# A change to a kernel

A Trainium2 kernel in raw Bass. Each change is traced through the code before it is run; then its result is given, and at the end why.

## The inputs

From the reference program:

~~~python
D_MODEL = 1024
BATCH = 1
SEQ = 512
DEPTH = 1
DEC_BATCH = 1
DEC_SEQ = 64
PAST_LEN = 512
CHUNK = 64
HEAD_DIM = 64
SWA_HEADS = 8
SWA_KV_HEADS = 2
SWA_GROUP = SWA_HEADS // SWA_KV_HEADS
WINDOW = 128
WINDOW_CHUNKS = WINDOW // CHUNK
SB_HEADS = 8
SB_BLOCK = 128
N_BUCKETS = 32
MAX_DISTANCE = 128
D_FF = 4 * D_MODEL
EPS = 1e-6
NEG_INF = -1e30
SWA_Q = SWA_HEADS * HEAD_DIM
SWA_KV = SWA_KV_HEADS * HEAD_DIM
SB_W = SB_HEADS * HEAD_DIM
D_IN = SWA_Q + 2 * SWA_KV + 3 * SB_W + 2 * D_MODEL
SPLITS = (SWA_Q, SWA_Q + SWA_KV, SWA_Q + 2 * SWA_KV, SWA_Q + 2 * SWA_KV + SB_W,
          SWA_Q + 2 * SWA_KV + 2 * SB_W, SWA_Q + 2 * SWA_KV + 3 * SB_W)
kernel_name = "streaming_swa_sink_stickbreak_hybrid_step"
_drawn_inputs = setup_inputs
def setup_inputs(seed: int = 0) -> dict:
    key = jax.random.key(seed)
    ks = jax.random.split(key, 20)
    f = jnp.float32
    def nrm(k, shape, scale):
        return jax.random.normal(k, shape, f) * scale
    swa_cache = min(WINDOW, PAST_LEN)
    return {
        "x_prompt": nrm(ks[0], (BATCH, SEQ, D_MODEL), 1.0),
        "x_sample": nrm(ks[1], (DEC_BATCH, DEC_SEQ, D_MODEL), 1.0),
        "cache_swa_k": nrm(ks[2], (DEPTH, DEC_BATCH, swa_cache, SWA_KV_HEADS, HEAD_DIM), 1.0),
        "cache_swa_v": nrm(ks[3], (DEPTH, DEC_BATCH, swa_cache, SWA_KV_HEADS, HEAD_DIM), 1.0),
        "cache_sb_k": nrm(ks[4], (DEPTH, DEC_BATCH, PAST_LEN, SB_HEADS, HEAD_DIM), 1.0),
        "cache_sb_v": nrm(ks[5], (DEPTH, DEC_BATCH, PAST_LEN, SB_HEADS, HEAD_DIM), 1.0),
        "rel_bias_table": nrm(ks[6], (N_BUCKETS, SWA_HEADS), 0.1),
        "g_norm1": 1.0 + nrm(ks[7], (DEPTH, D_MODEL), 0.05),
        "w_in": nrm(ks[8], (DEPTH, D_MODEL, D_IN), D_MODEL ** -0.5),
        "swa_sinks": nrm(ks[9], (DEPTH, SWA_HEADS), 0.5),
        "w_proj_a": nrm(ks[10], (DEPTH, SWA_Q, D_MODEL), SWA_Q ** -0.5),
        "w_proj_b": nrm(ks[11], (DEPTH, SB_W, D_MODEL), SB_W ** -0.5),
        "w_out": nrm(ks[12], (DEPTH, D_MODEL, D_MODEL), D_MODEL ** -0.5),
        "g_norm2": 1.0 + nrm(ks[13], (DEPTH, D_MODEL), 0.05),
        "w_up": nrm(ks[14], (DEPTH, D_MODEL, D_FF), D_MODEL ** -0.5),
        "w_down": nrm(ks[15], (DEPTH, D_FF, D_MODEL), D_FF ** -0.5),
        "g_final": 1.0 + nrm(ks[16], (D_MODEL,), 0.05),
    }
def setup_inputs(seed=0):
    import zlib
    import numpy as np
    out = dict(_drawn_inputs(seed))
    spreads = {}
    factors = {'cache_sb_k': 2.857, 'rel_bias_table': 8.0, 'swa_sinks': 8.0}
    for name, (base, spread) in spreads.items():
        noise = np.random.default_rng([zlib.crc32(name.encode()), seed]).standard_normal(out[name].shape)
        drawn = base * np.exp(spread * noise) if base else spread * noise
        out[name] = __import__('jax').numpy.asarray(drawn.astype(out[name].dtype))
    for name, factor in factors.items():
        out[name] = (out[name] * factor).astype(out[name].dtype)
    return out
~~~

## The kernel

This version passes the check below. Parts that the changes do not touch are left out, as marked.

~~~python
from contextlib import ExitStack
import numpy as np
import concourse.bass as bass
from concourse import mybir
F32 = mybir.dt.float32
F32R = mybir.dt.float32r
BF16 = mybir.dt.bfloat16
I32 = mybir.dt.int32
ALU = mybir.AluOpType
ACT = mybir.ActivationFunctionType
P = 128
D = 1024
KT = D // P
SEQ, NEW = 512, 64
TOK = SEQ + NEW
HALF = TOK // 2
TT = SEQ // P
PAST, WIN, CH = 512, 128, 64
HD, SBH, SWH, KVH = 64, 8, 8, 2
FF = 4 * D
EPS = 1e-6
SCALE = HD ** -0.5
NEG = -1e30
SIGN = -2 ** 31
QKV = 18
QA, KA, VA, QB, KB, VB = 0, 4, 5, 6, 10, 14
GATES = QKV * P
NB, RELS = 32, 384
BODIES = 28
SBW = 1408
KEYS = SEQ + WIN + NEW
def width(t):
    return P if t < TT else NEW
def build(nc, x_prompt, x_sample, cache_swa_k, cache_swa_v, cache_sb_k, cache_sb_v, rel_table, g1, w_in, sinks,
          w_pa, w_pb, w_out, g2, w_up, w_down, gf, consts, onehot, y_prompt, y_sample, p_swa_k, p_swa_v,
          p_sb_k, p_sb_v, s_swa_k, s_swa_v, s_sb_k, s_sb_v):
    with ExitStack() as ctx:
        def sem(name):
            return ctx.enter_context(nc.semaphore(name))
        base = -(-nc.sbuf_base // 64) * 64
        def at(name, shape, dt, off):
            return nc.alloc_sbuf_tensor_at(name, shape, dt, offset=base + off)
        top = [0]
        def keep(name, shape, dt=F32):
            size = int(np.prod(shape[1:])) * (2 if dt == BF16 else 4)
            t = at(name, shape, dt, top[0])
            top[0] += -(-size // 32) * 32
            return t
        w_hi = keep("w_hi", [P, 4, KT, P], F32R)
        w_lo = keep("w_lo", [P, 4, KT, P], F32R)
        raw = keep("raw", [P, 2, KT, 2 * P])
# ... lines 52 to 56 left out
        ident = keep("ident", [P, P])
        suffix = keep("suffix", [P, P], F32R)
        neg_ones = keep("neg_ones", [P, P], F32R)
        ident_b = keep("ident_b", [P, P], BF16)
        mask2 = keep("mask2", [P, 2 * P], BF16)
        smask = keep("smask", [P, 4 * NEW], BF16)
        gcol = keep("gcol", [P, 2 * KT])
        qscale = keep("qscale", [P, QKV])
        nsink = keep("nsink", [P, SWH])
        ones1 = keep("ones1", [P, 1])
        ss = keep("ss", [P, 8])
        rtok = keep("rtok", [P, 8])
        mx = keep("mx", [P, 2, 2])
        negm = keep("negm", [P, 2, 2])
        snk = keep("snk", [P, 2, 2])
        den = keep("den", [P, 2, 2])
        rden = keep("rden", [P, 2, 2])
        wk = top[0]
        def work(name, shape, off, dt=F32):
            return at(name, shape, dt, wk + off)
# ... lines 77 to 102 left out
        frow = work("frow", [SWH, RELS], 94976)
        oneh = work("oneh", [NB, RELS], 97024)
        table = work("table", [NB, SWH], 99072)
        x_rows = work("x_rows", [P, TT + 1, D], 61952)
        junk = work("junk", [P, D], 82432)
        rrep = work("rrep", [P, TT + 1, P], 86528)
        cst = work("cst", [P, 448], 89088)
        grow = work("grow", [2 * KT, P], 99200)
        mg = work("mg", [P, 2, 2, TOK], 0)
        h_hi = work("h_hi", [P, KT, TOK], 0, F32R)
        h_lo = work("h_lo", [P, KT, TOK], 18432, F32R)
        sq_sum = work("sq_sum", [P, TOK], 36864)
        sq = work("sq", [P, 2, TOK], 39168)
# ... lines 116 to 120 left out
        pan = ctx.enter_context(nc.psum_tensor("pan", [P, 2, 2, 512], F32))
        att = ctx.enter_context(nc.psum_tensor("att", [P, 4, 512], F32))
        x_spill = nc.dram_tensor("x_spill", [P, KT, TOK], F32, kind="Internal").ap()
        toep = nc.dram_tensor("toep", [SWH, P, RELS], F32, kind="Internal").ap()
        raw_in = [sem("raw_in0"), sem("raw_in1")]
        w_hi_ready, w_lo_ready = sem("w_hi_ready"), sem("w_lo_ready")
        tile_out = sem("tile_out")
        tile_taken = sem("tile_taken")
        x_in = [sem(f"x_in{t}") for t in range(TT + 1)]
        const_in = sem("const_in")
        consts_ready = sem("consts_ready")
        gcol_out, gcol_ready = sem("gcol_out"), sem("gcol_ready")
        xT_out, xT_ready, h_hi_ready, h_ready = sem("xT_out"), sem("xT_ready"), sem("h_hi_ready"), sem("h_ready")
        ss_ready, ss_out, mean_ready, root_ready, rtok_ready = sem("ss_ready"), sem("ss_out"), sem("mean_ready"), sem("root_ready"), sem("rtok_ready")
        rrep_ready, rms_out, rms_ready = sem("rrep_ready"), sem("rms_out"), sem("rms_ready")
        spilled = sem("spilled")
        frow_out, frow_ready, toep_out, bias_in = sem("frow_out"), sem("frow_ready"), sem("toep_out"), sem("bias_in")
# ... lines 138 to 147 left out
        gate_ready, ma_gated = sem("gate_ready"), sem("ma_gated")
        mf_ready, m_hi_ready, m_ready = sem("mf_ready"), sem("m_hi_ready"), sem("m_ready")
        x_back = sem("x_back")
        sq_ready, sq_added, h2_hi_ready, h2_ready = sem("sq_ready"), sem("sq_added"), sem("h2_hi_ready"), sem("h2_ready")
        uf_ready, u_hi_ready, u_ready = sem("uf_ready"), sem("u_hi_ready"), sem("u_ready")
        xo_out, xo_ready, gf_in, y_ready_v, y_ready_a = sem("xo_out"), sem("xo_ready"), sem("gf_in"), sem("y_ready_v"), sem("y_ready_a")
        zero_ready = sem("zero_ready")
        stored = sem("stored")
        def sw_cols(t):
            return slice(0, WIN + NEW) if t == TT else slice(P, 2 * P) if t == 0 else slice(0, 2 * P)
        def proj_tile(n):
            return 4 * (n // 4) + 2 * (n % 2) + (n // 2) % 2
        def halves(ap):
            return ap.rearrange("p (h t) -> p h t", h=2)
        def pan_out(buf):
            return pan[:, buf, :, 0:HALF]
        def att_wide(pair):
            return att[:, 2 * pair:2 * pair + 2, :].rearrange("p b n -> p (b n)")[:, 0:TOK]
        def first_panel(b):
            return b * 4 + 2
        def slot4(j):
            return (j + 2) % 4
        BANK = {"A": 0, "B": 512, "C": 1024}
        PROMPT_W = {"A": 512, "B": 512, "C": 384}
        SAMPLE_W = {"A": 512, "B": 512, "C": 256}
        PROMPT_KB = {0: (0, 0, 0, 512), 1: (2, 1024, 128, 384), 2: (1, 512, 256, 256), 3: (1, 768, 256, 256)}
        SAMPLE_KB = {0: (0, 0), 1: (0, 256), 2: (1, 512), 3: (1, 768), 4: (2, 1024)}
        PROMPT_ORDER, SAMPLE_ORDER = "BCA", "CBA"
        SW_ORDER = [TT, 0, 1, 2, 3]
        block = ctx.enter_context(nc.Block())
        @block.sync
        def _(sp_):
            def load(slot, d, view, free):
                if free is not None:
                    sp_.wait_ge(w_lo_ready, free)
                for h in range(2):
                    sp_.dma_start(raw[:, slot, 4 * h:4 * h + 4, :], view(h)).then_inc(raw_in[slot], 16)
            def wide(w, c):
                v = w.rearrange("(k p) n -> p k n", p=P)
                return lambda h: v[:, 4 * h:4 * h + 4, bass.ts(c, 256)]
            def proj(w, c):
                v = w.rearrange("(k p) n -> p k n", p=P)
                return lambda h: v[:, :, c * 512 + 256 * h:c * 512 + 256 * h + 256]
            for t in range(TT):
                sp_.dma_start(x_rows[:, t, :], x_prompt[t * P:(t + 1) * P, :]).then_inc(x_in[t], 16)
            sp_.dma_start(x_rows[0:NEW, TT, :], x_sample).then_inc(x_in[TT], 16)
            load(0, 0, wide(w_in, 0), None)
            load(1, 1, wide(w_in, 1), None)
            load(0, 2, wide(w_in, 2), 2)
            sp_.dma_start(ckaR[:], cache_swa_k).then_inc(ca_in, 16)
            sp_.wait_ge(frow_ready, 1)
            sp_.dma_start(toep, frow[:].unsqueeze(1).to_broadcast([SWH, P, RELS])).then_inc(toep_out, 16)
            sp_.wait_ge(toep_out, 16)
            sp_.wait_ge(h_ready, KT)
            sp_.wait_ge(ss_ready, TT + 1)
            sp_.dma_start(bias[:], bass.AP(toep.tensor, P - 1, [[RELS - 1, P], [P * RELS, SWH], [1, 2 * P]])).then_inc(bias_in, 16)
            sp_.wait_ge(rms_ready, 1)
            sp_.dma_start(vaR[:, TT, :], cache_swa_v).then_inc(ca_in, 16)
# ... lines 206 to 257 left out
        def _(pool):
            def split(slot, rs, j, ready):
                pool.wait_ge(w_hi_ready, ready)
                nc.gpsimd.tensor_tensor(w_lo[:, slot, :, :], raw[:, rs, :, j * P:(j + 1) * P],
                                        w_hi[:, slot, :, :].bitcast(F32), ALU.subtract).then_inc(w_lo_ready, 1)
            split(0, 0, 0, 1)
            split(1, 0, 1, 2)
            with pool.Fori(0, 7) as b:
                for j in range(4):
                    split(slot4(j), 1 - j // 2, j % 2, first_panel(b) + j + 1)
            with pool.Fori(7, 9) as b:
                for j in range(4):
                    split(slot4(j), 1 - j // 2, j % 2, first_panel(b) + j + 1)
                    pool.wait_ge(gate_ready, (b - 7) * 4 + j + 1)
                    nc.gpsimd.tensor_tensor(m_a[:, (b - 7) * 4 + j, :], m_a[:, (b - 7) * 4 + j, :],
                                            gate[:, (b - 7) * 4 + j, :], ALU.mult).then_inc(ma_gated, 1)
            with pool.Fori(9, BODIES) as b:
                for j in range(4):
                    split(slot4(j), 1 - j // 2, j % 2, first_panel(b) + j + 1)
        @block.scalar
        def _(act):
            def round_w(panel, j, loads):
                act.wait_ge(raw_in[1 - j // 2], loads * 32)
                act.wait_ge(tile_out, 2 * panel - 6)
                nc.scalar.activation(w_hi[:, slot4(j), :, :], raw[:, 1 - j // 2, :, (j % 2) * P:(j % 2 + 1) * P],
                                     ACT.Copy).then_inc(w_hi_ready, 1)
            def round_at(n):
                act.wait_ge(raw_in[n // 2 % 2], (n // 4 + 1) * 32)
                act.wait_ge(tile_out, 2 * n - 6)
                nc.scalar.activation(w_hi[:, n % 4, :, :], raw[:, n // 2 % 2, :, (n % 2) * P:(n % 2 + 1) * P], ACT.Copy).then_inc(w_hi_ready, 1)
            def round_next(b, j):
                round_w(first_panel(b) + 4 + j, j, b + 2 + (j // 2))
            act.dma_start(table[:], rel_table).then_inc(const_in, 16)
            act.dma_start(oneh[:], onehot).then_inc(const_in, 16)
            act.dma_start(cst[:], consts).then_inc(const_in, 16)
            act.dma_start(grow[0:KT, :], g1.rearrange("(k p) -> k p", p=P)).then_inc(const_in, 16)
            act.dma_start(grow[KT:2 * KT, :], g2.rearrange("(k p) -> k p", p=P)).then_inc(const_in, 16)
            act.dma_start(nsink[:], sinks.unsqueeze(0).to_broadcast([P, SWH])).then_inc(const_in, 16)
            act.wait_ge(frow_out, 1)
            nc.scalar.activation(frow[:], att[0:SWH, 3, 0:RELS], ACT.Copy).then_inc(frow_ready, 1)
            act.wait_ge(zero_ready, 1)
            for t in range(TT + 1):
                n = width(t)
                act.wait_ge(x_in[t], 16)
                if t:
                    act.wait_ge(ss_ready, t)
                nc.scalar.activation(junk[0:n, :], x_rows[0:n, t, :], ACT.Square, accum_out=ss[0:n, t:t + 1]).then_inc(ss_ready, 1)
            act.wait_ge(raw_in[0], 32)
            for j in range(2):
                nc.scalar.activation(w_hi[:, j, :, :], raw[:, 0, :, j * P:(j + 1) * P], ACT.Copy).then_inc(w_hi_ready, 1)
            act.wait_ge(gcol_ready, 1)
            for k in range(KT):
                act.wait_ge(xT_ready, k + 1)
                nc.scalar.activation(a_hi[:, k, :], xT[:, k, :], ACT.Copy, scale=gcol[:, k:k + 1]).then_inc(h_hi_ready, 1)
            act.wait_ge(mean_ready, 1)
            nc.scalar.activation(rtok[:, 0:TT + 1], ss[:, 0:TT + 1], ACT.Sqrt).then_inc(root_ready, 1)
            act.preload_act_table_set("natural_log_exp_and_others")
            act.wait_ge(raw_in[1], 32)
            for j in range(2):
                nc.scalar.activation(w_hi[:, 2 + j, :, :], raw[:, 1, :, j * P:(j + 1) * P], ACT.Copy).then_inc(w_hi_ready, 1)
            for n in range(4, 11):
                round_at(n)
            for i in range(2):
                for q in range(2):
                    def g(n):
                        return i * 10 + (5 * q + n)
                    def exps(n):
                        w, r = width(SW_ORDER[n]), (5 * q + n) % 2
                        ks = sw_cols(SW_ORDER[n])
                        act.wait_ge(snk_ready, g(n) + 1)
                        for e in range(2):
                            nc.scalar.activation(s_sw[0:w, r, e, ks], s_sw[0:w, r, e, ks], ACT.Exp, bias=negm[0:w, r, e:e + 1],
                                                 accum_out=den[0:w, r, e:e + 1])
                        nc.scalar.activation(snk[0:w, r, :], snk[0:w, r, :], ACT.Exp).then_inc(exp_ready, 1)
                    def take_pT(n):
                        t, r = SW_ORDER[n], (5 * q + n) % 2
                        act.wait_ge(pT_out, g(n) + 1)
                        if t == TT:
                            for kb, kn in ((0, P), (1, NEW)):
                                last = nc.scalar.activation(pT[0:kn, r, 2 * kb:2 * kb + 2, 0:NEW],
                                                            att[0:kn, 2, kb * 256:kb * 256 + 256].rearrange("p (e n) -> p e n", e=2)[:, :, 0:NEW], ACT.Copy)
                        else:
                            lo = 256 if t == 0 else 0
                            last = nc.scalar.activation(pT[:, r, lo // P:, :].rearrange("p a n -> p (a n)"), att[:, 2, lo:], ACT.Copy)
                        last.then_inc(pT_ready, 1)
# ... lines 343 to 357 left out
            for j in range(4):
                act.wait_ge(ckT_out, j + 1)
                nc.scalar.activation(cKT[:, j, :], att[:, 2 + j % 2, :], ACT.Copy).then_inc(ckT_ready, 1)
            round_at(21)
            for t in range(TT + 1):
# ... lines 363 to 365 left out
            def sb_logs(u, order, wid):
                for n, bank in enumerate(order):
                    cs = slice(BANK[bank], BANK[bank] + wid[bank])
                    act.wait_ge(nabs_ready, u * 3 + n + 1)
                    nc.scalar.activation(sp[:, cs], sp[:, cs], ACT.Exp).then_inc(e_ready, 1)
                    if n:
                        ln(u, n - 1, order, wid)
                ln(u, 2, order, wid)
            def ln(u, n, order, wid):
                cs = slice(BANK[order[n]], BANK[order[n]] + wid[order[n]])
                act.wait_ge(e_ready, u * 3 + n + 1)
                nc.scalar.activation(sp[:, cs], sp[:, cs], ACT.Ln, bias=1.0).then_inc(l_ready, 1)
            def sb_weights(u, order, wid):
                for n, bank in enumerate(order):
                    act.wait_ge(tail_out, u * 3 + n + 1)
                    nc.scalar.activation(sp[:, BANK[bank]:BANK[bank] + wid[bank]], att[:, BANK[bank] // 512, 0:wid[bank]],
                                         ACT.Exp).then_inc(a_ready, 1)
# ... lines 383 to 390 left out
            def sigmoids(i):
                for j in range(4):
                    act.wait_ge(tile_taken, 2 * (first_panel(i + 5) + j) + 2)
                    gt = gate[:, (i % 2) * 4 + j, :]
                    nc.scalar.activation(gt, gt, ACT.Sigmoid).then_inc(gate_ready, 1)
            def sb_pair(i, with_gates):
                for q in range(2):
                    u = i * 2 + (2 + q)
                    sb_logs(u, PROMPT_ORDER, PROMPT_W)
                    round_next(i + 5, 2 * q)
                    if q == 0 and with_gates:
                        sigmoids(i - 1)
                        act.preload_act_table_set("natural_log_exp_and_others")
                    sb_weights(u, PROMPT_ORDER, PROMPT_W)
                    round_next(i + 5, 2 * q + 1)
                    act.wait_ge(sbo_out, u + 1)
                    nc.scalar.activation(ob_hi[q * HD:(q + 1) * HD, i, 0:SEQ], att[0:HD, 3, :], ACT.Copy).then_inc(sbo_hi, 1)
# ... lines 408 to 411 left out
            for n in range(KT):
                act.wait_ge(mf_ready, n + 1)
                nc.scalar.activation(a_hi[:, proj_tile(n), :], mg[:, n % 2, 1, :], ACT.Copy).then_inc(m_hi_ready, 1)
                if n % 2:
                    round_next(9, n // 2)
            for n in range(KT):
                act.wait_ge(tile_taken, 2 * (first_panel(10) + n) + 2)
                nc.scalar.activation(h_hi[:, n, :], xT[:, n, :], ACT.Copy, scale=gcol[:, KT + n:KT + n + 1]).then_inc(h2_hi_ready, 1)
                act.wait_ge(sq_added, n + 1)
                nc.scalar.activation(sq[:, n % 2, :], xT[:, n, :], ACT.Square).then_inc(sq_ready, 1)
                round_next(10 + n // 4, n % 4)
            def root(n):
                act.wait_ge(mean_ready, n)
                nc.scalar.activation(rtok[:, 0:TT + 1], ss[:, 0:TT + 1], ACT.Sqrt).then_inc(root_ready, 1)
            def up_body(c, i, norm=False):
                for j in range(4):
                    round_next(c * 4 + i + 12, j)
                    if norm and j == 0:
                        root(2)
                    act.wait_ge(uf_ready, c * 8 + i * 4 + (j + 1))
                    nc.scalar.activation(a_hi[:, i * 4 + j, :], up_f[:, j % 2, :], ACT.Copy).then_inc(u_hi_ready, 1)
            act.preload_act_table(ACT.Sqrt)
            up_body(0, 0, norm=True)
# ... lines 435 to 442 left out
            for n in range(KT):
# ... lines 444 to 446 left out
                if n >= 2:
                    act.wait_ge(sq_added, 10 + n)
                nc.scalar.activation(sq[:, n % 2, :], xT[:, n, :], ACT.Square).then_inc(sq_ready, 1)
            root(3)
            act.wait_ge(rtok_ready, 3)
            for t in (1, 3):
                nc.scalar.activation(x_out[:, t, :], x_out[:, t, :], ACT.Copy, scale=rtok[:, t:t + 1]).then_inc(y_ready_a, 1)
        @block.vector
        def _(dve):
            dve.wait_ge(const_in, 6 * 16)
            nc.vector.memset(ss[:], 1.0).then_inc(zero_ready, 1)
            nc.vector.tensor_copy(ident[:], cst[:, 0:P])
            nc.vector.memset(ones1[:], 1.0).then_inc(consts_ready, 1)
            nc.vector.tensor_copy(suffix[:], cst[:, P:2 * P])
            nc.vector.memset(neg_ones[:].bitcast(F32), -1.0)
            nc.vector.tensor_copy(ident_b[:], cst[:, 0:P])
            nc.vector.memset(mask2[:, 0:P], NEG)
            nc.vector.tensor_copy(mask2[:, P:2 * P], cst[:, 2 * P:3 * P])
            for h in range(4):
                nc.vector.tensor_copy(smask[:, h * NEW:(h + 1) * NEW], cst[:, 3 * P:3 * P + NEW])
            for first, last_, value in ((0, 4, SCALE), (4, 6, 1.0), (6, 10, SCALE), (10, QKV, 1.0)):
                nc.vector.memset(qscale[:, first:last_], value)
            nc.vector.tensor_scalar(nsink[:], nsink[:], -1.0, None, ALU.mult).then_inc(consts_ready, 1)
            dve.wait_ge(gcol_out, 1)
            nc.vector.tensor_copy(gcol[:], att[:, 2, 0:2 * KT]).then_inc(gcol_ready, 1)
            def h_low(k):
                dve.wait_ge(h_hi_ready, k + 1)
                dve.wait_ge(xT_ready, k + 1)
                nc.vector.scalar_tensor_tensor(out=a_lo[:, k, :], in0=xT[:, k, :], scalar=gcol[:, k:k + 1],
                                               in1=a_hi[:, k, :].bitcast(F32), op0=ALU.mult, op1=ALU.subtract).then_inc(h_ready, 1)
            dve.wait_ge(gcol_ready, 1)
            for k in range(KT):
                dve.wait_ge(xT_out, k + 1)
                nc.vector.tensor_copy(xT[:, k, :], att_wide(k % 2)).then_inc(xT_ready, 1)
                if k:
                    h_low(k - 1)
            h_low(KT - 1)
            def token_rms(n, spread=True):
                dve.wait_ge(root_ready, n)
                nc.vector.reciprocal(rtok[:, 0:TT + 1], rtok[:, 0:TT + 1]).then_inc(rtok_ready, 1)
                dve.wait_ge(rtok_ready, n)
                if spread:
                    out = (rrep, rrep2)[n - 1]
                    nc.vector.tensor_copy(out[:], rtok[:, 0:TT + 1].unsqueeze(2).to_broadcast([P, TT + 1, P])).then_inc(rrep_ready, 1)
                    dve.wait_ge(rms_out, n)
                    nc.vector.tensor_copy(rms[:], att_wide(0)).then_inc(rms_ready, 1)
                    dve.wait_ge(rms_ready, n)
            dve.wait_ge(ss_ready, TT + 1)
            nc.vector.tensor_scalar(ss[:, 0:TT + 1], ss[:, 0:TT + 1], 1.0 / D, EPS, ALU.mult, ALU.add).then_inc(mean_ready, 1)
            token_rms(1)
            def take_qkv(panel, tile, buf):
                dve.wait_ge(tile_out, 2 * panel + 2)
                nc.vector.scalar_tensor_tensor(out=halves(qkvT[:, tile, :]), in0=pan_out(buf), scalar=qscale_of(tile),
                                               in1=halves(rms[:]), op0=ALU.mult, op1=ALU.mult).then_inc(tile_taken, 2)
            def qscale_of(tile):
                return qscale[:, bass.ds(tile, 1)] if not isinstance(tile, int) else qscale[:, tile:tile + 1]
            for n in range(4):
# ... lines 504 to 529 left out
                    def g(n):
                        return i * 10 + (5 * q + n)
# ... lines 532 to 547 left out
                    def norm(n):
                        t, r = SW_ORDER[n], (5 * q + n) % 2
                        w, ks = width(t), sw_cols(t)
                        dve.wait_ge(exp_ready, g(n) + 1)
                        nc.vector.tensor_tensor(den[0:w, r, :], den[0:w, r, :], snk[0:w, r, :], ALU.add).then_inc(den_ready, 1)
                        dve.wait_ge(den_ready, g(n) + 1)
                        nc.vector.reciprocal(rden[0:w, r, :], den[0:w, r, :]).then_inc(rden_ready, 1)
                        dve.wait_ge(rden_ready, g(n) + 1)
                        for e in range(2):
                            last = nc.vector.tensor_scalar(s_sw[0:w, r, e, ks], s_sw[0:w, r, e, ks], rden[0:w, r, e:e + 1], None, ALU.mult)
                        last.then_inc(p_ready, 1)
                    def outputs(n):
                        w, c0 = width(SW_ORDER[n]), SW_ORDER[n] * P
                        dve.wait_ge(swo_out, g(n) + 1)
                        for e in range(2):
                            last = nc.vector.tensor_copy(oa_hi[e * HD:(e + 1) * HD, i * 2 + q, c0:c0 + w], att[0:HD, 3, e * P:e * P + w])
                        last.then_inc(swo_hi, 1)
                        dve.wait_ge(swo_hi, g(n) + 1)
                        for e in range(2):
                            cols = oa_hi[e * HD:(e + 1) * HD, i * 2 + q, c0:c0 + w]
                            last = nc.vector.tensor_tensor(oa_lo[e * HD:(e + 1) * HD, i * 2 + q, c0:c0 + w],
                                                           att[0:HD, 3, e * P:e * P + w], cols.bitcast(F32), ALU.subtract)
                        last.then_inc(swo_taken, 1)
                    def panel(j):
                        n = 7 + 4 * i + 2 * q + j
                        take_qkv(n, n, n % 2)
# ... lines 574 to 624 left out
            def stage(i):
                nc.vector.tensor_copy(k_st[:], qkvT[:, i + KB, 0:SEQ])
                nc.vector.tensor_copy(q_st[:], qkvT[:, i + QB, 0:SEQ]).then_inc(sb_staged, 1)
# ... lines 628 to 644 left out
            def m_low(n):
                dve.wait_ge(m_hi_ready, n + 1)
                nc.vector.tensor_tensor(a_lo[:, proj_tile(n), :], mg[:, n % 2, 1, :], a_hi[:, proj_tile(n), :].bitcast(F32),
                                        ALU.subtract).then_inc(m_ready, 1)
# ... lines 649 to 669 left out
            def mean(n):
                dve.wait_ge(ss_out, n)
                nc.vector.tensor_scalar(ss[:, 0:TT], att[:, 0, 0:TT], 1.0 / D, EPS, ALU.mult, ALU.add)
                nc.vector.tensor_scalar(ss[0:NEW, TT:TT + 1], att[0:NEW, 0, TT:TT + 1], 1.0 / D, EPS, ALU.mult, ALU.add).then_inc(mean_ready, 1)
            mean(1)
            token_rms(2)
            def up_body(c, i):
                for j in range(4):
                    dve.wait_ge(tile_out, 2 * (first_panel(c * 4 + i + 12) + j) + 2)
                    nc.vector.tensor_tensor(halves(up_t[:, j % 2, :]), pan_out(j % 2), halves(rms[:]), ALU.mult).then_inc(tile_taken, 2)
                    dve.wait_ge(tile_taken, 2 * (first_panel(c * 4 + i + 12) + j) + 2)
                    nc.vector.scalar_tensor_tensor(out=up_f[:, j % 2, :], in0=up_t[:, j % 2, :], scalar=0.0, in1=up_t[:, j % 2, :],
                                                   op0=ALU.max, op1=ALU.mult).then_inc(uf_ready, 1)
                    dve.wait_ge(u_hi_ready, c * 8 + i * 4 + (j + 1))
                    nc.vector.tensor_tensor(a_lo[:, i * 4 + j, :], up_f[:, j % 2, :], a_hi[:, i * 4 + j, :].bitcast(F32),
                                            ALU.subtract).then_inc(u_ready, 1)
# ... lines 686 to 696 left out
            def take_rows(n):
                b0 = 2 * (n % 2)
                dve.wait_ge(xo_out, n + 1)
                gn = gf_b[:, n * P:(n + 1) * P]
                nc.vector.tensor_tensor(x_out[:, 0:TT, n * P:(n + 1) * P], att[:, b0, :].rearrange("p (t f) -> p t f", t=TT),
                                        gn.unsqueeze(1).to_broadcast([P, TT, P]), ALU.mult)
                nc.vector.tensor_tensor(x_out[0:NEW, TT, n * P:(n + 1) * P], att[0:NEW, b0 + 1, 0:P], gn[0:NEW, :], ALU.mult).then_inc(xo_ready, 1)
            for n in range(KT):
                dve.wait_ge(tile_out, 2 * (first_panel(26) + n) + 2)
                nc.vector.tensor_tensor(halves(xT[:, n, :]), pan_out(n % 2), halves(xT[:, n, :]), ALU.add).then_inc(tile_taken, 2)
                dve.wait_ge(sq_ready, KT + n + 1)
                dve.wait_ge(sq_added, 11 + n)
                nc.vector.tensor_tensor(sq_sum[:], sq_sum[:], sq[:, n % 2, :], ALU.add).then_inc(sq_added, 1)
                if n:
                    take_rows(n - 1)
# ... lines 712 to 715 left out
            for t in (0, 2, 4):
                w = width(t)
                nc.vector.tensor_scalar(x_out[0:w, t, :], x_out[0:w, t, :], rtok[0:w, t:t + 1], None, ALU.mult).then_inc(y_ready_v, 1)
        @block.tensor
        def _(pe):
            def mm3(out, wh, wl, xh, xl, first, last):
                for n, (w, x) in enumerate(((wh, xh), (wh, xl), (wl, xh))):
                    for h in range(2):
                        got = nc.tensor.matmul(out[:, h, 0:HALF], w, x[:, h * HALF:(h + 1) * HALF],
                                               start=first and n == 0, stop=last and n == 2)
                return got
            def panel(number, slot, buf, hi, lo, ks=range(KT), part=(0, KT), ready=None, taken=True):
                if part[0] == 0:
                    pe.wait_ge(w_lo_ready, number + 1)
                    if taken:
                        pe.wait_ge(tile_taken, 2 * number - 2)
                for n in range(*part):
                    k = ks[n]
                    if ready:
                        pe.wait_ge(ready[0], ready[1] + n + 1)
                    got = mm3(pan[:, buf, :, :], w_hi[:, slot, k, :], w_lo[:, slot, k, :], hi[:, k, :], lo[:, k, :], n == 0, n == KT - 1)
                if part[1] == KT:
                    got.then_inc(tile_out, 2)
            def half_panel(number, c2, slot, hi, lo, last=None):
                if c2 == 0:
                    pe.wait_ge(w_lo_ready, number + 1)
                pe.wait_ge(tile_taken, 2 * number - 1 + c2)
                for k in range(4):
                    if last and k == 3:
                        pe.wait_ge(*last)
                    got = mm3(pan[:, c2, :, :], w_hi[:, slot, 4 * c2 + k, :], w_lo[:, slot, 4 * c2 + k, :], hi[:, k, :], lo[:, k, :], k == 0, k == 3)
                got.then_inc(tile_out, 1)
            pe.wait_ge(const_in, 6 * 16)
            nc.tensor.matmul(att[0:SWH, 3, 0:RELS], table[:], oneh[:], start=True, stop=True).then_inc(frow_out, 1)
            pe.wait_ge(consts_ready, 1)
            nc.tensor.transpose(att[:, 2, 0:2 * KT], grow[:], ident[0:2 * KT, 0:2 * KT]).then_inc(gcol_out, 1)
            for k in range(KT):
                for t in range(TT + 1):
                    n = width(t)
                    if k == 0:
                        pe.wait_ge(x_in[t], 16)
                    if t == 0 and k == 1:
                        pe.wait_ge(frow_ready, 1)
                        pe.wait_ge(gcol_ready, 1)
                    if t == 0 and k >= 2:
                        pe.wait_ge(xT_ready, k - 1)
                    got = nc.tensor.transpose(att_wide(k % 2)[:, t * P:t * P + n], x_rows[0:n, t, k * P:(k + 1) * P], ident[0:n, 0:n])
                got.then_inc(xT_out, 1)
            panel(0, 0, 0, a_hi, a_lo, ready=(h_ready, 0), taken=False)
            def spread_rms(n, rep):
                pe.wait_ge(rrep_ready, n)
                for t in range(TT + 1):
                    w = width(t)
                    got = nc.tensor.matmul(att_wide(0)[:, t * P:t * P + w], rep[0:w, t, :], ident[0:w, 0:w], start=True, stop=True)
                got.then_inc(rms_out, 1)
            pe.wait_ge(xT_ready, KT)
            pe.wait_ge(h_hi_ready, KT)
            spread_rms(1, rrep)
            panel(1, 1, 1, a_hi, a_lo, taken=False)
            for n in range(2, 7):
                panel(n, n % 4, n % 2, a_hi, a_lo)
            pe.wait_ge(tile_taken, 12)
            pe.wait_ge(rms_ready, 1)
            pe.wait_ge(ca_in, 32)
            for t in range(TT):
# ... lines 781 to 783 left out
            nc.tensor.transpose(att[0:NEW, 1, 2 * P:3 * P], qkvT[:, KA, SEQ:TOK], ident[:])
            nc.tensor.transpose(att[:, 1, 3 * P:4 * P], ckaR[:], ident[:]).then_inc(va_out, 1)
            pe.wait_ge(va_rows, 3)
            pe.wait_ge(sw_staged, 1)
            for i in range(2):
                for q in range(2):
                    def g(n):
                        return i * 10 + (5 * q + n)
# ... lines 792 to 803 left out
                    def key_blocks(t):
                        return [(0, TT, P), (1, TT + 1, NEW)] if t == TT else [(1, 0, P)] if t == 0 else [(0, t - 1, P), (1, t, P)]
                    def transpose_p(n):
                        t, r = SW_ORDER[n], (5 * q + n) % 2
                        w = width(t)
                        pe.wait_ge(p_ready, g(n) + 1)
                        if g(n):
                            pe.wait_ge(pT_ready, g(n))
                        for kb, _, kn in key_blocks(t):
                            for e in range(2):
                                c = (2 * kb + e) * P
                                got = nc.tensor.transpose(att[0:kn, 2, c:c + w], s_sw[0:w, r, e, kb * P:kb * P + kn], ident[0:w, 0:w])
                        got.then_inc(pT_out, 1)
                    def values(n):
                        t, r = SW_ORDER[n], (5 * q + n) % 2
                        w, blocks = width(t), key_blocks(t)
                        pe.wait_ge(pT_ready, g(n) + 1)
                        if g(n):
                            pe.wait_ge(swo_taken, g(n))
                        for m, (kb, vt, kn) in enumerate(blocks):
                            got = nc.tensor.matmul(att[0:HD, 3, 0:256].rearrange("p (e n) -> p e n", e=2)[:, :, 0:w],
                                                   vaR[0:kn, vt, i * HD:(i + 1) * HD], pT[0:kn, r, 2 * kb:2 * kb + 2, 0:w], start=m == 0, stop=m == len(blocks) - 1)
                        got.then_inc(swo_out, 1)
                    def part(j, ks):
                        n = 7 + 4 * i + 2 * q + j
                        panel(n, n % 4, n % 2, a_hi, a_lo, part=ks)
# ... lines 830 to 849 left out
            def rows(first, t, bank):
                n = width(t)
                for f in range(4):
                    got = nc.tensor.transpose(att[0:n, bank, f * P:(f + 1) * P], qkvT[:, first + f, t * P:t * P + n], ident[:])
                got.then_inc(rows_out, 1)
# ... lines 855 to 867 left out
            panel(QKV - 1, (QKV - 1) % 4, (QKV - 1) % 2, a_hi, a_lo)
            pe.wait_ge(tile_taken, 2 * QKV)
            pe.wait_ge(krows_ready, TT + 1)
            for t in range(TT + 1):
# ... lines 872 to 874 left out
            def acc(out, lhsT, rhs, start=False, stop=False):
                return nc.tensor.matmul(out, lhsT, rhs, start=start, stop=stop, skip_group_check=True)
# ... lines 877 to 889 left out
            def tails(u, order, banks):
                for n, bank in enumerate(order):
                    pe.wait_ge(sp_split, u * 3 + (n + 1))
                    for out, terms in banks[bank]:
                        for m, (matrix, lo, c, w) in enumerate(terms):
                            for part in (sp_hi, sp_lo):
                                got = acc(out[:, lo:lo + w], matrix[:], part[:, c:c + w], stop=m == len(terms) - 1 and part is sp_lo)
                    got.then_inc(tail_out, 1)
# ... lines 898 to 905 left out
                prompt_tails["ABC"[bank]].append((att[:, bank, c % 512:c % 512 + w],
                                                  [(suffix if k2 == kb else neg_ones, PROMPT_KB[k2][2] - q0, PROMPT_KB[k2][1], PROMPT_KB[k2][3])
                                                   for k2 in range(kb, 4)]))
            for u in range(2):
                if u == 0:
                    pe.wait_ge(ckT_ready, 4)
                    pe.wait_ge(consts_ready, 2)
                    pe.wait_ge(vrows_ready, TT + 1)
                else:
                    pe.wait_ge(a_ready, 3)
                sample_scores(u)
                half_panel(18 + 2 * u, 0, slot4(2 * u), oa_hi, oa_lo)
                half_panel(18 + 2 * u, 1, slot4(2 * u), oa_hi, oa_lo)
# ... lines 919 to 931 left out
            def prompt_scores(q):
                rows = slice(q * HD, (q + 1) * HD)
                def qk(kb, out, q0, **flags):
                    return acc(out, k_st[rows, kb * P:(kb + 1) * P], q_st[rows, q0:SEQ], **flags)
# ... lines 936 to 938 left out
                acc(att[:, 1, 256:512], ident_b[:], mask2[:])
                qk(3, att[:, 1, 384:512], 384, stop=True).then_inc(z_out, 1)
                qk(1, att[:, 2, 0:384], 128, start=True)
                acc(att[:, 2, 0:P], ident_b[:], strict, stop=True).then_inc(z_out, 1)
                qk(0, att[:, 0, :], 0, start=True)
                acc(att[:, 0, 0:P], ident_b[:], strict, stop=True).then_inc(z_out, 1)
            pe.wait_ge(tile_taken, 44)
            with pe.Fori(0, 4) as i:
# ... lines 947 to 971 left out
            def feature_sums(n):
                for t in range(TT + 1):
                    w = width(t)
                    got = nc.tensor.matmul(att[0:w, 0, t:t + 1], sq_sum[:, t * P:t * P + w], ones1[:], start=True, stop=True)
                got.then_inc(ss_out, 1)
# ... lines 977 to 990 left out
            def x_rows_out(n):
                pe.wait_ge(tile_taken, 2 * (first_panel(26) + n) + 2)
                if n >= 2:
                    pe.wait_ge(xo_ready, n - 1)
                for t in range(TT + 1):
                    w, b0 = width(t), 2 * (n % 2)
                    out = att[:, b0, t * P:(t + 1) * P] if t < TT else att[0:NEW, b0 + 1, 0:P]
                    got = nc.tensor.transpose(out, xT[:, n, t * P:t * P + w], ident[:])
                got.then_inc(xo_out, 1)
# ... lines 1000 to 1007 left out
def bucket_onehot():
    rel = np.arange(RELS) - (2 * P - 1)
    half, exact = NB // 2, NB // 4
    n = np.abs(rel)
    nf = np.maximum(n, 1).astype(np.float32)
    large = exact + (np.log(nf / np.float32(exact)) / np.float32(np.log(128 / exact)) * np.float32(half - exact)).astype(np.int32)
    bucket = np.where(rel > 0, half, 0) + np.where(n < exact, n, np.minimum(large, half - 1))
    return (np.arange(NB)[:, None] == bucket[None, :]).astype(np.float32)
def shape_constants():
    k, q = np.arange(P)[:, None], np.arange(P)[None, :]
    return np.concatenate([k == q, -1.0 * (k >= q), NEG * (k >= q), NEG * ((k >= q) | (k >= NEW))[:, 0:NEW]], axis=1).astype(np.float32)
def kernel(**inputs):
# ... lines 1020 to 1038 left out
    args = [nc.dram_tensor(k, v.shape, F32, kind="ExternalInput").ap() for k, v in arrays.items()]
    args += [nc.dram_tensor(f"out_{k}", shape, F32, kind="ExternalOutput").ap() for k, shape, _ in outs]
# ... lines 1041 to 1044 left out
~~~

## The check

Each version is built for the chip and then run in the instruction-level simulator with its race detector on. The run must end, and the outputs must be finite and agree with the reference within bounds. A version can fail by a data race, a semaphore race, a deadlock, NaN or inf, wrong values, a read of memory that it has not written, or a refusal by the build. The simulator fills memory that was never written with NaN and refuses most reads of bytes that still belong to an earlier tile.

## Change 1, to the kernel above

~~~diff
--- before.py
+++ after.py
@@ -66,6 +66,7 @@
         ones1 = keep("ones1", [P, 1])
         ss = keep("ss", [P, 8])
         rtok = keep("rtok", [P, 8])
+        corr = keep("corr", [P, 8])
         mx = keep("mx", [P, 2, 2])
         negm = keep("negm", [P, 2, 2])
         snk = keep("snk", [P, 2, 2])
@@ -106,7 +107,7 @@
         x_rows = work("x_rows", [P, TT + 1, D], 61952)
         junk = work("junk", [P, D], 82432)
         rrep = work("rrep", [P, TT + 1, P], 86528)
-        cst = work("cst", [P, 448], 89088)
+        cst = work("cst", [P, 320], 89088)
         grow = work("grow", [2 * KT, P], 99200)
         mg = work("mg", [P, 2, 2, TOK], 0)
         h_hi = work("h_hi", [P, KT, TOK], 0, F32R)
@@ -126,8 +127,8 @@
         w_hi_ready, w_lo_ready = sem("w_hi_ready"), sem("w_lo_ready")
         tile_out = sem("tile_out")
         tile_taken = sem("tile_taken")
-        x_in = [sem(f"x_in{t}") for t in range(TT + 1)]
-        const_in = sem("const_in")
+        x_in, xs_in = [sem("x_in0"), sem("x_in1")], sem("xs_in")
+        ident_in, grow_in, const_in = sem("ident_in"), sem("grow_in"), sem("const_in")
         consts_ready = sem("consts_ready")
         gcol_out, gcol_ready = sem("gcol_out"), sem("gcol_ready")
         xT_out, xT_ready, h_hi_ready, h_ready = sem("xT_out"), sem("xT_ready"), sem("h_hi_ready"), sem("h_ready")
@@ -151,7 +152,7 @@
         sq_ready, sq_added, h2_hi_ready, h2_ready = sem("sq_ready"), sem("sq_added"), sem("h2_hi_ready"), sem("h2_ready")
         uf_ready, u_hi_ready, u_ready = sem("uf_ready"), sem("u_hi_ready"), sem("u_ready")
         xo_out, xo_ready, gf_in, y_ready_v, y_ready_a = sem("xo_out"), sem("xo_ready"), sem("gf_in"), sem("y_ready_v"), sem("y_ready_a")
-        zero_ready = sem("zero_ready")
+        zero_ready, newton = sem("zero_ready"), sem("newton")
         stored = sem("stored")
         def sw_cols(t):
             return slice(0, WIN + NEW) if t == TT else slice(P, 2 * P) if t == 0 else slice(0, 2 * P)
@@ -188,9 +189,11 @@
             def proj(w, c):
                 v = w.rearrange("(k p) n -> p k n", p=P)
                 return lambda h: v[:, :, c * 512 + 256 * h:c * 512 + 256 * h + 256]
-            for t in range(TT):
-                sp_.dma_start(x_rows[:, t, :], x_prompt[t * P:(t + 1) * P, :]).then_inc(x_in[t], 16)
-            sp_.dma_start(x_rows[0:NEW, TT, :], x_sample).then_inc(x_in[TT], 16)
+            for part in range(2):
+                cols = slice(part * D // 2, (part + 1) * D // 2)
+                sp_.dma_start(x_rows[:, 0:TT, cols], x_prompt.rearrange("(t p) d -> p t d", p=P)[:, :, cols]).then_inc(x_in[part], 16)
+                if part == 0:
+                    sp_.dma_start(x_rows[0:NEW, TT, :], x_sample).then_inc(xs_in, 16)
             load(0, 0, wide(w_in, 0), None)
             load(1, 1, wide(w_in, 1), None)
             load(0, 2, wide(w_in, 2), 2)
@@ -287,31 +290,39 @@
                 nc.scalar.activation(w_hi[:, n % 4, :, :], raw[:, n // 2 % 2, :, (n % 2) * P:(n % 2 + 1) * P], ACT.Copy).then_inc(w_hi_ready, 1)
             def round_next(b, j):
                 round_w(first_panel(b) + 4 + j, j, b + 2 + (j // 2))
+            act.dma_start(ident[:], consts[:, 0:P]).then_inc(ident_in, 16)
+            act.dma_start(grow[0:KT, :], g1.rearrange("(k p) -> k p", p=P)).then_inc(grow_in, 16)
+            act.dma_start(grow[KT:2 * KT, :], g2.rearrange("(k p) -> k p", p=P)).then_inc(grow_in, 16)
+            act.dma_start(nsink[:], sinks.unsqueeze(0).to_broadcast([P, SWH])).then_inc(const_in, 16)
             act.dma_start(table[:], rel_table).then_inc(const_in, 16)
             act.dma_start(oneh[:], onehot).then_inc(const_in, 16)
-            act.dma_start(cst[:], consts).then_inc(const_in, 16)
-            act.dma_start(grow[0:KT, :], g1.rearrange("(k p) -> k p", p=P)).then_inc(const_in, 16)
-            act.dma_start(grow[KT:2 * KT, :], g2.rearrange("(k p) -> k p", p=P)).then_inc(const_in, 16)
-            act.dma_start(nsink[:], sinks.unsqueeze(0).to_broadcast([P, SWH])).then_inc(const_in, 16)
-            act.wait_ge(frow_out, 1)
-            nc.scalar.activation(frow[:], att[0:SWH, 3, 0:RELS], ACT.Copy).then_inc(frow_ready, 1)
+            act.dma_start(cst[:], consts[:, P:]).then_inc(const_in, 16)
             act.wait_ge(zero_ready, 1)
-            for t in range(TT + 1):
-                n = width(t)
-                act.wait_ge(x_in[t], 16)
-                if t:
-                    act.wait_ge(ss_ready, t)
-                nc.scalar.activation(junk[0:n, :], x_rows[0:n, t, :], ACT.Square, accum_out=ss[0:n, t:t + 1]).then_inc(ss_ready, 1)
-            act.wait_ge(raw_in[0], 32)
-            for j in range(2):
-                nc.scalar.activation(w_hi[:, j, :, :], raw[:, 0, :, j * P:(j + 1) * P], ACT.Copy).then_inc(w_hi_ready, 1)
             act.wait_ge(gcol_ready, 1)
+            def squares(n, t):
+                w = width(t)
+                if t == TT:
+                    act.wait_ge(xs_in, 16)
+                elif t == 0:
+                    act.wait_ge(x_in[0], 16)
+                    act.wait_ge(x_in[1], 16)
+                if n:
+                    act.wait_ge(ss_ready, n)
+                nc.scalar.activation(junk[0:w, :], x_rows[0:w, t, :], ACT.Square, accum_out=ss[0:w, t:t + 1]).then_inc(ss_ready, 1)
             for k in range(KT):
                 act.wait_ge(xT_ready, k + 1)
                 nc.scalar.activation(a_hi[:, k, :], xT[:, k, :], ACT.Copy, scale=gcol[:, k:k + 1]).then_inc(h_hi_ready, 1)
+                if k in (1, 3, 5, 7):
+                    squares(k // 2, (TT, 0, 1, 2)[k // 2])
+                if k in (4, 6):
+                    act.wait_ge(raw_in[0], 32)
+                    nc.scalar.activation(w_hi[:, k // 2 - 2, :, :], raw[:, 0, :, (k // 2 - 2) * P:(k // 2 - 1) * P], ACT.Copy).then_inc(w_hi_ready, 1)
+            squares(4, 3)
             act.wait_ge(mean_ready, 1)
             nc.scalar.activation(rtok[:, 0:TT + 1], ss[:, 0:TT + 1], ACT.Sqrt).then_inc(root_ready, 1)
             act.preload_act_table_set("natural_log_exp_and_others")
+            act.wait_ge(frow_out, 1)
+            nc.scalar.activation(frow[:], pan[0:SWH, 1, 0, 0:RELS], ACT.Copy).then_inc(frow_ready, 1)
             act.wait_ge(raw_in[1], 32)
             for j in range(2):
                 nc.scalar.activation(w_hi[:, 2 + j, :, :], raw[:, 1, :, j * P:(j + 1) * P], ACT.Copy).then_inc(w_hi_ready, 1)
@@ -453,22 +464,23 @@
                 nc.scalar.activation(x_out[:, t, :], x_out[:, t, :], ACT.Copy, scale=rtok[:, t:t + 1]).then_inc(y_ready_a, 1)
         @block.vector
         def _(dve):
-            dve.wait_ge(const_in, 6 * 16)
             nc.vector.memset(ss[:], 1.0).then_inc(zero_ready, 1)
-            nc.vector.tensor_copy(ident[:], cst[:, 0:P])
-            nc.vector.memset(ones1[:], 1.0).then_inc(consts_ready, 1)
-            nc.vector.tensor_copy(suffix[:], cst[:, P:2 * P])
-            nc.vector.memset(neg_ones[:].bitcast(F32), -1.0)
-            nc.vector.tensor_copy(ident_b[:], cst[:, 0:P])
-            nc.vector.memset(mask2[:, 0:P], NEG)
-            nc.vector.tensor_copy(mask2[:, P:2 * P], cst[:, 2 * P:3 * P])
-            for h in range(4):
-                nc.vector.tensor_copy(smask[:, h * NEW:(h + 1) * NEW], cst[:, 3 * P:3 * P + NEW])
+            nc.vector.memset(ones1[:], 1.0)
             for first, last_, value in ((0, 4, SCALE), (4, 6, 1.0), (6, 10, SCALE), (10, QKV, 1.0)):
                 nc.vector.memset(qscale[:, first:last_], value)
-            nc.vector.tensor_scalar(nsink[:], nsink[:], -1.0, None, ALU.mult).then_inc(consts_ready, 1)
             dve.wait_ge(gcol_out, 1)
-            nc.vector.tensor_copy(gcol[:], att[:, 2, 0:2 * KT]).then_inc(gcol_ready, 1)
+            nc.vector.tensor_copy(gcol[:], pan[:, 1, 1, 0:2 * KT]).then_inc(gcol_ready, 1)
+            def constants():
+                dve.wait_ge(ident_in, 16)
+                dve.wait_ge(const_in, 4 * 16)
+                nc.vector.tensor_copy(suffix[:], cst[:, 0:P])
+                nc.vector.memset(neg_ones[:].bitcast(F32), -1.0)
+                nc.vector.tensor_copy(ident_b[:], ident[:])
+                nc.vector.memset(mask2[:, 0:P], NEG)
+                nc.vector.tensor_copy(mask2[:, P:2 * P], cst[:, P:2 * P])
+                for h in range(4):
+                    nc.vector.tensor_copy(smask[:, h * NEW:(h + 1) * NEW], cst[:, 2 * P:2 * P + NEW])
+                nc.vector.tensor_scalar(nsink[:], nsink[:], -1.0, None, ALU.mult).then_inc(consts_ready, 1)
             def h_low(k):
                 dve.wait_ge(h_hi_ready, k + 1)
                 dve.wait_ge(xT_ready, k + 1)
@@ -482,8 +494,17 @@
                     h_low(k - 1)
             h_low(KT - 1)
             def token_rms(n, spread=True):
+                cols = slice(0, TT + 1)
                 dve.wait_ge(root_ready, n)
-                nc.vector.reciprocal(rtok[:, 0:TT + 1], rtok[:, 0:TT + 1]).then_inc(rtok_ready, 1)
+                nc.vector.reciprocal(rtok[:, cols], rtok[:, cols]).then_inc(newton, 1)
+                dve.wait_ge(newton, 3 * n - 2)
+                nc.vector.scalar_tensor_tensor(out=corr[:, cols], in0=rtok[:, cols], scalar=-0.5, in1=rtok[:, cols],
+                                               op0=ALU.mult, op1=ALU.mult).then_inc(newton, 1)
+                dve.wait_ge(newton, 3 * n - 1)
+                nc.vector.tensor_tensor(corr[:, cols], corr[:, cols], ss[:, cols], ALU.mult).then_inc(newton, 1)
+                dve.wait_ge(newton, 3 * n)
+                nc.vector.scalar_tensor_tensor(out=rtok[:, cols], in0=corr[:, cols], scalar=1.5, in1=rtok[:, cols],
+                                               op0=ALU.add, op1=ALU.mult).then_inc(rtok_ready, 1)
                 dve.wait_ge(rtok_ready, n)
                 if spread:
                     out = (rrep, rrep2)[n - 1]
@@ -494,6 +515,8 @@
             dve.wait_ge(ss_ready, TT + 1)
             nc.vector.tensor_scalar(ss[:, 0:TT + 1], ss[:, 0:TT + 1], 1.0 / D, EPS, ALU.mult, ALU.add).then_inc(mean_ready, 1)
             token_rms(1)
+            constants()
+            dve.wait_ge(consts_ready, 1)
             def take_qkv(panel, tile, buf):
                 dve.wait_ge(tile_out, 2 * panel + 2)
                 nc.vector.scalar_tensor_tensor(out=halves(qkvT[:, tile, :]), in0=pan_out(buf), scalar=qscale_of(tile),
@@ -745,22 +768,23 @@
                         pe.wait_ge(*last)
                     got = mm3(pan[:, c2, :, :], w_hi[:, slot, 4 * c2 + k, :], w_lo[:, slot, 4 * c2 + k, :], hi[:, k, :], lo[:, k, :], k == 0, k == 3)
                 got.then_inc(tile_out, 1)
-            pe.wait_ge(const_in, 6 * 16)
-            nc.tensor.matmul(att[0:SWH, 3, 0:RELS], table[:], oneh[:], start=True, stop=True).then_inc(frow_out, 1)
-            pe.wait_ge(consts_ready, 1)
-            nc.tensor.transpose(att[:, 2, 0:2 * KT], grow[:], ident[0:2 * KT, 0:2 * KT]).then_inc(gcol_out, 1)
+            pe.wait_ge(ident_in, 16)
             for k in range(KT):
+                if k % 4 == 0:
+                    pe.wait_ge(x_in[k // 4], 16)
+                if k >= 2:
+                    pe.wait_ge(xT_ready, k - 1)
                 for t in range(TT + 1):
                     n = width(t)
-                    if k == 0:
-                        pe.wait_ge(x_in[t], 16)
-                    if t == 0 and k == 1:
-                        pe.wait_ge(frow_ready, 1)
-                        pe.wait_ge(gcol_ready, 1)
-                    if t == 0 and k >= 2:
-                        pe.wait_ge(xT_ready, k - 1)
+                    if k == 0 and t == TT:
+                        pe.wait_ge(xs_in, 16)
                     got = nc.tensor.transpose(att_wide(k % 2)[:, t * P:t * P + n], x_rows[0:n, t, k * P:(k + 1) * P], ident[0:n, 0:n])
                 got.then_inc(xT_out, 1)
+                if k == 0:
+                    pe.wait_ge(grow_in, 2 * 16)
+                    nc.tensor.transpose(pan[:, 1, 1, 0:2 * KT], grow[:], ident[0:2 * KT, 0:2 * KT]).then_inc(gcol_out, 1)
+            pe.wait_ge(const_in, 4 * 16)
+            nc.tensor.matmul(pan[0:SWH, 1, 0, 0:RELS], table[:], oneh[:], start=True, stop=True).then_inc(frow_out, 1)
             panel(0, 0, 0, a_hi, a_lo, ready=(h_ready, 0), taken=False)
             def spread_rms(n, rep):
                 pe.wait_ge(rrep_ready, n)
@@ -771,6 +795,8 @@
             pe.wait_ge(xT_ready, KT)
             pe.wait_ge(h_hi_ready, KT)
             spread_rms(1, rrep)
+            pe.wait_ge(frow_ready, 1)
+            pe.wait_ge(gcol_ready, 1)
             panel(1, 1, 1, a_hi, a_lo, taken=False)
             for n in range(2, 7):
                 panel(n, n % 4, n % 2, a_hi, a_lo)
@@ -909,7 +935,7 @@
             for u in range(2):
                 if u == 0:
                     pe.wait_ge(ckT_ready, 4)
-                    pe.wait_ge(consts_ready, 2)
+                    pe.wait_ge(consts_ready, 1)
                     pe.wait_ge(vrows_ready, TT + 1)
                 else:
                     pe.wait_ge(a_ready, 3)
~~~

### Trace

1. Hunks in order.
- `corr`, 32 bytes, enters the kept area, so `wk` moves up 32.
- `cst` goes from 448 to 320 columns at 89088.
- `x_in` becomes two semaphores; `xs_in`, `ident_in`, `grow_in` and `newton` are new.
- Sync loads the prompt in two column halves.
- ACT loads `ident` directly, reorders its DMAs, mixes squares and two weight roundings into the `a_hi` loop, and copies `frow` from `pan[0:SWH, 1, 0]` after the root.
- DVE drops its early constants, reads `gcol` from `pan[:, 1, 1]`, runs `constants()` after `token_rms(1)`, and adds a Newton step.
- PE moves both small products to `pan` buffer 1, with new waits before panel 1 and `consts_ready` 1 in place of 2.

2. Input DMAs. Part 0 covers columns 0:512 and part 1 covers 512:1024, each over `[128, 4, 512]`. The source `(t p) d -> p t d` has the same shape. The destination's partition stays in dim 0, as the Trainium skill's DMA page demands. Each `x_in` semaphore counts one DMA to 16, and `xs_in` one. PE takes `x_in[0]` at k=0 (columns 0:512 serve k=0..3), `x_in[1]` at k=4, and `xs_in` before t=4 of k=0. `squares` reads whole rows: t=4 waits `xs_in`, and t=0 waits both halves; t=1..3 follow on the same engine. No column is read before it lands.

3. Counted DMAs. `grow_in` gets two increments and is waited at 32. `const_in` gets `nsink`, `table`, `oneh`, `cst`: 64, waited as `4 * 16` on PE and DVE. Only full totals are waited, so a partial completion of several DMAs cannot satisfy them. `ident_in` is waited at 16 by its one DMA.

4. Constant slices. `consts` has 128+128+128+64 = 448 columns; `consts[:, P:]` has 320. `suffix` reads 0:128, the mask reads 128:256, and `smask` reads 256:320. Each matches the old slice less 128, and the last ends exactly at 320. `ident` is F32 and keeps the k == q block; `ident_b` is copied from it after `ident_in`.

5. PSUM. `pan` holds four banks: buffer 0 has two, buffer 1 has two. `gcol` goes to buffer 1's second bank, `[128, 16]` from a `[16, 128]` input and a 16 by 16 identity. The `frow` product takes 384 columns of its first bank. `panel(0)` writes buffer 0 only. Could `panel(1)` overwrite either before it is read? `pe.wait_ge(frow_ready, 1)` and `pe.wait_ge(gcol_ready, 1)` precede it, both incremented by the reading instructions. The DVE read of `gcol` and the PE write of `frow` use different banks, so the collision warned of by the Trainium skill's PSUM page does not arise.

6. `att` during transposes. k=0 uses banks 0-1, k=1 uses banks 2-3, both free now. k=2 waits `xT_ready` 1, and k=7 waits 6, the copy of k=5 out of the same pair. `spread_rms` follows `xT_ready` 8.

7. Is there a startup cycle? PE finishes k=0, waits for `grow`, and increments `gcol_out`. DVE then copies `gcol`, then xT 0; ACT passes `gcol_ready` and `xT_ready` 1 and writes `a_hi` 0. At k=2 PE's wait for `xT_ready` 1 depends on nothing later in PE. ACT at k=4 waits `raw_in[0]` 32; load 0 has no slot wait. It rounds slot 0 from columns 0:128, and at k=6 slot 1 from 128:256. Pool's first split raises `w_lo_ready` to 1 for `panel(0)`. The chain runs forward.

8. Squares. k=1,3,5,7 call n=0,1,2,3 with t=4,0,1,2, and the tail calls n=4 with t=3. Each after the first waits `ss_ready` n, protecting `junk`. After five, DVE raises `mean_ready`, ACT roots, DVE corrects and raises `rrep_ready`. PE reaches that after `panel(0)`, which needs `h_ready` 8, already given by `h_low(7)`. ACT's later `frow` copy waits only `frow_out`, issued before `panel(0)`. Sync's `toep` waits `frow_ready`, and Sync had already issued weight loads 0, 1 and 2. `load(0, 2)` needs `w_lo_ready` 2, available after k=6. No cycle appears.

9. Newton arithmetic. With y near 1/sqrt(v), `corr` becomes -0.5·y², then -0.5·v·y², and `(corr + 1.5)*y` is the right correction. `ss` holds v after `mean_ready`. The waits are 1,2,3 for n=1, 4,5,6 for n=2 and 7,8,9 for n=3; each value has one producer before it. That also covers the same-engine read-after-write, which the Trainium skill's Vector page says DRAIN does not make safe. Rows 64:128 of column 4 are seeded by `memset(ss[:], 1.0)`, so they are finite and written. The operands are all SBUF from partition 0.

10. Removed increments. `ones1` and `qscale` are set before the `gcol` copy. Does PE read `ones1` unordered? `feature_sums` comes after `consts_ready` 1, raised by a later DVE instruction than the memset. `consts_ready` now totals 1, and the one printed PE wait was changed to 1. The DVE wait after `constants()` covers `nsink`. Any wait in the left-out lines is unseen.

11. Longer lives in the work area. `cst` occupies 89088 to 90368 and is now read after `rms_ready`, whereas Sync's `vaR[:, TT, :]` load follows `pe`-fed `rms_ready` 1. If `vaR` lay over `cst`, that would race, but the address of `vaR` is left out. `bias` likewise waits for `h_ready` and `ss_ready`, not for `constants()`, and its address is left out too. Printed neighbours clear it: `junk` ends at 86528, `rrep` at 89088, `frow` starts at 94976. No printed line shows an overlap. The same holds for `frow`, `oneh`, `table` and `grow`: `toep_out` precedes the `bias` load, and `frow_ready` follows the reads of `oneh` and `table`.

12. Space. The kept growth is 32 bytes; the full total cannot be formed from printed lines.

13. Forecast: every printed chain closes. The riskiest new access is the late use of `pan` buffer 1 for `frow`, closed by `pe.wait_ge(frow_ready, 1)` before `panel(1)`. The residual risk is an unseen work buffer over `cst`, which would appear as a data race. A pass is expected.

Verdict before the run: it passes the check (chance of passing: 70 in 100).

### Result

The version passed the check.

## Why change 1 passed

A near version failed with a data race:

~~~text
RaceCondition: Single-core race (core 0)
READ(qscale_63) without proper synchronization with prior op WRITE(qscale_63) which is DVE instruction #36, but this READ is only synchronized with DVE instructions through #26.
Prior Instruction I-1521 : DVE Memset out=[dt.float32@qscale_63_set:[[18, 128], [1, 4]]] mode=Const constant=1040187392 
[cut]
~~~

From that version to this one:

~~~diff
--- before.py
+++ after.py
@@ -467,4 +467,6 @@
             nc.vector.memset(ss[:], 1.0).then_inc(zero_ready, 1)
             nc.vector.memset(ones1[:], 1.0)
+            for first, last_, value in ((0, 4, SCALE), (4, 6, 1.0), (6, 10, SCALE), (10, QKV, 1.0)):
+                nc.vector.memset(qscale[:, first:last_], value)
             dve.wait_ge(gcol_out, 1)
             nc.vector.tensor_copy(gcol[:], pan[:, 1, 1, 0:2 * KT]).then_inc(gcol_ready, 1)
@@ -479,6 +481,4 @@
                 for h in range(4):
                     nc.vector.tensor_copy(smask[:, h * NEW:(h + 1) * NEW], cst[:, 2 * P:2 * P + NEW])
-                for first, last_, value in ((0, 4, SCALE), (4, 6, 1.0), (6, 10, SCALE), (10, QKV, 1.0)):
-                    nc.vector.memset(qscale[:, first:last_], value)
                 nc.vector.tensor_scalar(nsink[:], nsink[:], -1.0, None, ALU.mult).then_inc(consts_ready, 1)
             def h_low(k):
@@ -517,4 +517,5 @@
             token_rms(1)
             constants()
+            dve.wait_ge(consts_ready, 1)
             def take_qkv(panel, tile, buf):
                 dve.wait_ge(tile_out, 2 * panel + 2)
~~~

The rule behind the message: a Vector read of bytes that an earlier Vector instruction wrote needs a wait that covers that write, or an explicit drain, in between; the Trainium skill's Vector page likewise says that DRAIN does not protect a same-engine read-after-write.

The fragile place is `qscale`, written by four Vector memsets and read through `qscale_of(tile)` in `take_qkv`. In the near version those memsets sat inside `constants()`, after `token_rms(1)`. Their completion reached `consts_ready` through the later `nsink` instruction, but no Vector wait on it followed. The message shows this: the `WRITE(qscale_63)` is DVE instruction #36, the value 1040187392 is the bit pattern of 0.125 (`SCALE`), the range is the first four columns, and the read was synchronised only through #26.

This version has two guards. The memsets now stand before the `gcol` copy, whose `.then_inc(gcol_ready, 1)` is met by `dve.wait_ge(gcol_ready, 1)` ahead of the `xT` loop. In addition, `dve.wait_ge(consts_ready, 1)` follows `constants()` and orders all its writes before `take_qkv`. Each guard looks sufficient for `qscale`. The kernel before the change had the first guard: memsets, `gcol` copy, then the wait on `gcol_ready`.

On a chip. No chip run of this version is shown, and a pass in the simulator leaves that open.

The trace in hindsight. The forecast rested mainly on steps 5 to 9, which close PSUM reuse, the startup chain and the Newton waits. Step 10 came nearest to the real risk: it places `qscale` "before the `gcol` copy" but never follows its Vector reader in `take_qkv`, and ties the wait after `constants()` to `nsink` alone. Step 13 ranks `pan` buffer 1 as riskiest; the near run points to `qscale`. Step 9's values 7, 8, 9 assume a third `token_rms` call in left-out lines. Step 11 left the addresses of `vaR` and `bias` open, and step 10 the unseen waits; the pass settles these for the simulator's check only.

To carry over. When constant setup on the Vector engine moves later in its stream, take each constant it writes, find its first Vector reader, and name the semaphore wait that covers the write, or the explicit drain, between the write and that read.
